# A change to a kernel

A Trainium2 kernel in raw Bass. Each change is traced through the code before it is run; then its result is given, and at the end why.

## The inputs

From the reference program:

~~~python
D_MODEL = 1024
BATCH = 1
SEQ = 512
DEPTH = 1
DEC_BATCH = 8
DEC_SEQ = 1
PAST_LEN = 2048
PAGE_SIZE = 128
HEAD_DIM = D_MODEL // 16
NSA_HEADS = 8
NSA_KV_HEADS = 2
NSA_GROUP = NSA_HEADS // NSA_KV_HEADS
MLSTM_HEADS = 4
POOL_GROUPS = 4
NSA_W = NSA_HEADS * HEAD_DIM
KV_W = NSA_KV_HEADS * HEAD_DIM
MLSTM_W = MLSTM_HEADS * HEAD_DIM
POOL_W = POOL_GROUPS * HEAD_DIM
MIX_W = NSA_W + MLSTM_W + POOL_W
IN_SPLITS = (NSA_W, 6 * KV_W, 3 * NSA_HEADS, 3 * MLSTM_W, 2 * MLSTM_HEADS, MLSTM_W, POOL_W)
IN_W = NSA_W + 6 * KV_W + 3 * NSA_HEADS + 3 * MLSTM_W + 2 * MLSTM_HEADS + MLSTM_W + POOL_W
CMP_STRIDE = 16
CMP_LEN = 2 * CMP_STRIDE
SLC_BLOCK = 64
SLC_RATIO = SLC_BLOCK // CMP_STRIDE
N_SEL = 16
WINDOW = 512
Q_BLOCK = 128
MLSTM_CHUNK = 64
POOL_WINDOWS = (2, 4, 8, 16)
POOL_STATE = 15
D_FF = 2816
FFN_CONV = 3
RMS_EPS = 1e-6
NEG = -1e30
FORCE = 1e6
kernel_name = 'hybrid_nsa_mlstm_pool_decoder_step'
~~~

The reference program's inputs, by name, type and shape:

~~~text
x_prompt: float32 [1, 512, 1024]
x_sample: float32 [8, 1, 1024]
cache_k: float32 [1, 160, 128, 2, 2, 64]
cache_v: float32 [1, 160, 128, 2, 2, 64]
cache_win_k: float32 [1, 8, 512, 2, 64]
cache_win_v: float32 [1, 8, 512, 2, 64]
state_mlstm_C: float32 [1, 8, 4, 64, 64]
state_mlstm_n: float32 [1, 8, 4, 64]
state_mlstm_m: float32 [1, 8, 4]
state_pool: float32 [1, 8, 15, 256]
state_ffn_conv: float32 [1, 8, 2, 5632]
page_table: int32 [8, 16]
c_prompt: float32 [1, 1024]
c_sample: float32 [8, 1024]
norm1_g: float32 [1, 1024]
norm2_g: float32 [1, 1024]
ada_w: float32 [1, 1024, 6144]
ada_b: float32 [1, 6144]
w_in: float32 [1, 1024, 2592]
nsa_cmp_pos: float32 [1, 2, 32, 64]
nsa_cmp_w: float32 [1, 2, 64, 64]
nsa_cmp_b: float32 [1, 2, 64]
mlstm_gate_b: float32 [1, 8]
pool_w: float32 [1, 4, 64, 64]
pool_scale: float32 [1, 256]
w_out: float32 [1, 1024, 1024]
ffn_w_up: float32 [1, 1024, 5632]
ffn_conv_w: float32 [1, 3, 5632]
ffn_conv_b: float32 [1, 5632]
ffn_w_down: float32 [1, 2816, 1024]
final_g: float32 [1024]
~~~

## The kernel

This version passes the check below. Parts that the changes do not touch are left out, as marked.

~~~python
from contextlib import ExitStack
import numpy as np
import concourse.bass as bass
from concourse import mybir
F32 = mybir.dt.float32
F32R = mybir.dt.float32r
I32 = mybir.dt.int32
ALU = mybir.AluOpType
ACT = mybir.ActivationFunctionType
AX = mybir.AxisListType.X
P = 128
D = 1024
KD = D // P
S = 512
NB = 8
T = S + NB
# ... lines 17 to 19 left out
NH = 8
PAGE = 128
NPG = 16
NPHYS = 160
HALF = NPG // 2
NCB = 127
NCP = S // 16 - 1
# ... lines 27 to 30 left out
SCALE = HD ** -0.5
# ... lines 32 to 43 left out
def _layout(parts):
    at, out = 0, {}
# ... lines 46 to 49 left out
PAR, NPAR = _layout([("g1", 8), ("g2", 8), ("gf", 8), ("ada_b", 48), ("conv_w", 132), ("conv_b", 44), ("pool_s", 2),
                     ("wpos", 64), ("bk", 1), ("gate_b", 1), ("igb", 1), ("fgb", 1), ("c", 72),
                     ("cw", 256), ("bv", 128), ("pw", 256), ("mn", 64), ("mm", 1)])
CON, NCON = _layout([("ident", 128), ("ones", 128), ("mean", 128), ("cq", 128), ("ct", 128), ("cadd", 124), ("cmul", 124),
# ... lines 54 to 67 left out
ITEMS = PART1 + PART2 + LATE
# ... lines 69 to 73 left out
def places():
    out = []
    for g in range(NSLOT):
        turn = (g - N_A) % (RAW + EXTRA)
        if g < EARLY:
            out.append(("early", g))
        elif g >= NMAIN:
            out.append(("early", g - NMAIN))
        elif N_A <= g < len(PART1) and turn >= RAW:
            out.append(("extra", turn - RAW))
        elif N_A <= g < len(PART1):
            out.append(("raw", (N_A + turn) % RAW))
        else:
            out.append(("raw", g % RAW))
    return out
TOKEN_ITEMS = [n for n, (kind, t, _) in enumerate(PART1) if kind == "in" and t >= N_FM]
PLACE = places()
BEFORE = [max((o for o in range(g) if PLACE[o] == PLACE[g]), default=None) for g in range(NSLOT)]
def events(first, last):
    soft = {9: "slc_exp", 18: "flip"}
    out, pend = [], []
    for n in range(first, last):
        kind, t, _ = PART1[n]
        out.append(("lin", n))
        out += pend
# ... lines 99 to 110 stand in the diff
            out += pend
            pend = []
    return out + pend
EVENTS_A, EVENTS_B = events(0, N_A), events(N_A, len(PART1))
def trunk_kernel(nc, xT, wst, par_d, con_d, hot_d, ltri_d, pt_d, cacheA, cacheV, winK, winV, mC, mst, plst, ffst,
                 o_y, o_fm, o_vn, o_st, o_snv, o_wk, o_wv, o_C, o_m, o_pool, o_sC, o_sn, o_sm, o_spool, o_ffp, o_ffs):
    with ExitStack() as ctx:
        def sb(name, shape, dt=F32):
            return ctx.enter_context(nc.sbuf_tensor(name, shape, dt))
        def sem(name):
            return ctx.enter_context(nc.semaphore(name))
        base = -(-nc.sbuf_base // 32) * 32
        arena = sb("arena", [P, 30210])
        def at(name, col, shape, dt=F32):
            return nc.alloc_sbuf_tensor_at(name, shape, dt, offset=base + 4 * col)
        mix = arena[:, 0:4160].rearrange("p (k n) -> p k n", k=KD)
        hR = at("hR", 4160, [P, 2, KD, T], F32R)
        fR = at("fR", 12480, [P, 2, FH, T], F32R)
        big = arena[:, 12480:27464]
        pT = big[:, 0:17 * T].rearrange("p (t n) -> p t n", t=17)
        pages = big[:, 17 * T:17 * T + 2 * HALF * 384].rearrange("p (s j n) -> p s j n", s=2, j=HALF)
        early = [v[:, g * D:(g + 1) * D] for v in (big, arena[:, 4160:12480]) for g in range(EARLY // 2)]
        extra = [arena[:, 4160 + at:4160 + at + D] for at in (1024, 2048, 6144)]
# ... lines 134 to 150 left out
        qs = sb("qs", [P, NB, NH])
        sall_all = sb("sall", [P, NPG * P + NB])
        sall = sall_all[0:64, :]
        scm = sb("scm", [64, P])
        vc = sb("vc", [P, NB, P])
        ptt = sb("ptt", [1, NB * NPG], I32)
        def lay(at, parts):
            out = []
            for n in parts:
# ... lines 160 to 166 stand in the diff
        sn, gN, cout, smr, cst = lay(27464, [1152, 96, 260, 214, 1024])
        gN = gN.rearrange("p (i n) -> p i n", i=ST)
        cout = cout.rearrange("p (h n) -> p h n", h=4)
        tmpv = cst
        KEEP = 4160
        ctmp, kN, wj, dt_, wk, hN, r36, mro, hot = lay(KEEP, [1024, 1024, 1280, 1024, 256, 1024, 512, 512, HOT])
        mrow = arena[:, KEEP + 7168:KEEP + 8192].rearrange("p (a n) -> p a n", a=2)
        kN = kN.rearrange("p (t i n) -> p t i n", t=2, i=ST)
        dt_ = dt_.rearrange("p (a n) -> p a n", a=2)
        wj = (wj, arena[:, 0:1280])
        wk = [v.rearrange("p (j n) -> p j n", j=ST) for v in (wk, arena[:, 1280:1536])]
        hN = hN.rearrange("p (i n) -> p i n", i=ST)
        lfo, zro, bro = sq[:, 0, 0:S], sq[:, 1, 0:S], rstd[:, 0:S]
        pr, prT = lay(KEEP, [2048, 2048])
        md, pc = arena[:, KEEP + 5120:KEEP + 6144], arena[:, KEEP + 7168:KEEP + 7168 + 32 * NCP]
        mds = arena[:, KEEP + 8192:KEEP + 8208]
# ... lines 183 to 187 left out
        zp = (arena[:, KEEP + 3072:KEEP + 3072 + 15 + S], arena[:, 1400:1400 + 15 + S])
        swin, ptS = lay(12480 + 17 * T + NB * S, [520, (NPG + ST + 3) * 64])
        rank, simp, sel = lay(0, [NSB * NSB, 136, 4 * 34])
# ... lines 191 to 195 left out
        yab, sil, ffst_t = lay(0, [2 * T, T, 704])
        ffo_s, ffo_p, zb = lay(23920, [704, 88, 2 * (T + 2)])
# ... lines 198 to 202 left out
        lateT = arena[:, 2264:2264 + D]
        kct = sb("kct", [P, P])
        pcT = sb("pcT", [P, 2, P])
        vcp = sb("vcp", [P, P])
        pooled = sb("pooled", [P, 2, P])
# ... lines 208 to 215 left out
        zsum = sb("zsum", [P, 2, NB])
        mout = sb("mout", [4, 2])
        mv = sb("mv", [P, 32])
        qc = sb("qc", [P, 16])
# ... lines 220 to 225 stand in the diff
        ssx = sb("ssx", [64, 16])
        ps = ctx.enter_context(nc.psum_tensor("ps", [P, 8, 512], F32))
        def con_(name, a=0, b=None, rows=P):
            at, n = CON[name]
            return con[0:rows, at + a:at + (n if b is None else b)]
        def par_(name, a=0, b=None, lo=0, hi=P):
            at, n = PAR[name]
            return par[lo:hi, at + a:at + (n if b is None else b)]
        ident = con_("ident")
# ... lines 235 to 249 left out
        cache_landed = [sem(f"cache_landed{i}") for i in range(2)]
        vcache_landed = [sem(f"vcache_landed{i}") for i in range(2)]
        win_landed, vwin_landed = sem("win_landed"), [sem(f"vwin_landed{i}") for i in range(2)]
        vmul_ready, vmul_used = sem("vmul_ready"), sem("vmul_used")
# ... lines 254 to 260 left out
        silu_exp, silu_ready = sem("silu_exp"), sem("silu_ready")
        xn_ready, h_sample = sem("xn_ready"), sem("h_sample")
        evac_act, evac_dve = sem("evac_act"), sem("evac_dve")
        qs_ready = sem("qs_ready")
        slc_scored, slc_evac = sem("slc_scored"), sem("slc_evac")
# ... lines 266 to 271 stand in the diff
                                                        sem("rt_evac"))
        act_step = sem("act_step")
        bc_evac = sem("bc_evac")
# ... lines 275 to 302 left out
        def raw_slot(g):
            kind, i = PLACE[g]
            return raw[:, i] if kind == "raw" else (early if kind == "early" else extra)[i].rearrange("p (k n) -> p k n", k=KD)
        def landed(g):
            kind, i = PLACE[g]
# ... lines 308 to 310 left out
        def raw_wait(eng, g):
            kind, i = PLACE[g]
# ... lines 313 to 321 left out
        OFF = [0, 512, 896, 1152]
        block = ctx.enter_context(nc.Block())
        @block.sync
        def _(sp):
# ... lines 326 to 336 left out
            def load_half(i):
                b, s = i // 2, i % 2
                if i >= 2:
                    sp.wait_ge(comp_done, i - 1)
                    sp.wait_ge(slc_scored, i - 1)
                for j, pg in enumerate(page_numbers(i)):
                    sp.dma_start(pages[:, s, j, :], cacheA[bass.ds(pg, 1), :, :].rearrange("a p n -> (a p) n"))\
                      .then_inc(cache_landed[s], 16)
# ... lines 345 to 356 left out
            sp.wait_ge(comp_done, 2 * NB)
# ... lines 358 to 448 left out
        def _(pool):
            G = nc.gpsimd
            pool.dma_start(ptt[:, :], pt_d).then_inc(table_landed, 16)
            nc.gpsimd.memset(qs[:, :, :], 0.0).then_inc(memset_done, 1)
            nc.gpsimd.memset(vm[:, :, :, HD:HD + 1], 1.0).then_inc(memset_done, 1)
# ... lines 454 to 466 stand in the diff
                ins.then_inc(pool_step, 1)
                pool.wait_ge(pool_step, chain[0])
            def pool_heads():
# ... lines 470 to 512 left out
        def _(pe):
            mm = nc.tensor.matmul
            def norm_sum(k):
                pe.wait_ge(sq_ready, k + 1)
                mm(ps[:, 4, 0:TH], con_("mean"), sq[:, k % 2, 0:TH], start=(k == 0), stop=(k == KD - 1))
                mm(ps[:, 5, 0:TH], con_("mean"), sq[:, k % 2, TH:T], start=(k == 0), stop=(k == KD - 1)).then_inc(sq_used, 1)
            def norm_total(n):
                pe.wait_ge(sum_ready, n * (KD - 1))
                mm(ps[:, 4, 0:TH], con_("mean"), rstd[:, 0:TH], start=True, stop=True)
                mm(ps[:, 5, 0:TH], con_("mean"), rstd[:, TH:T], start=True, stop=True).then_inc(total_done, 1)
            PASSES = [(0, 0), (0, 1), (1, 0)]
            def product(n):
                kind, t, chunks = ITEMS[n]
                a = 2 * (n % 2)
                if kind == "ada":
                    raw_wait(pe, n)
                    for k in range(KD):
                        last = mm(ps[strips[k % 4], a, 0:P], sc[:, k, :], raw_slot(n)[:, k, :], start=(k < 4), stop=(k >= 4))
                    last.then_inc(slot_done, 1)
                    return
                for j in range(chunks):
# ... lines 534 to 537 left out
                    if (kind, t) in (("in", 0), ("out", 0), ("up", 0)):
                        v = ("in", "out", "up").index(kind)
                        pe.wait_ge(h_hi, v * KD + j + 1)
                        pe.wait_ge(h_lo, v * KD + j + 1)
                    if kind in ("down0", "down1") and t == 0:
                        pe.wait_ge(f_lo, FH * (kind == "down1") + j + 1)
                    src = fR if kind[:4] == "down" else hR
                    for q, (wp, hp) in enumerate(PASSES):
                        for half in range(2):
                            last = mm(ps[:, a + half, 0:TH], wR[:, i % 2, wp, k, :], src[:, hp, j, half * TH:(half + 1) * TH],
                                      start=(j == 0 and q == 0), stop=(j == chunks - 1 and q == 2))
                    if k == KD - 1:
                        last.then_inc(slot_done, 1)
                    elif j == chunks - 1:
# ... lines 552 to 557 stand in the diff
            count = {"slc": 0, "turn": 0}
            def step(ev):
                if ev[0] == "lin":
                    n = ev[1]
# ... lines 562 to 571 left out
                elif ev[0] == "turn":
                    n = ev[1]
# ... lines 574 to 576 left out
                    mm(ps[:, 2 * (n % 2) + 1, 0:9], turned(n, count["turn"]), fold[:, 0:9], start=True, stop=True).then_inc(turn_done, 1)
                    count["turn"] += 1
                elif ev[0] == "tokens":
                    n = ev[1]
                    pe.wait_ge(evac_act, n + 1)
                    v = sq[:, n % 2, :]
                    for i in range(ST):
                        nc.tensor.transpose(ps[:, 2 * (n % 2), i * P:(i + 1) * P], v[:, i * P:(i + 1) * P], ident)
                    nc.tensor.transpose(ps[0:NB, 2 * (n % 2) + 1, 0:P], v[:, S:T], ident).then_inc(tokens_done, 1)
                elif ev[0] == "slc":
                    _, b, s = ev
                    pe.wait_ge(cache_landed[s], 16 * HALF * (b + 1))
                    pe.wait_ge(qs_ready, 1)
# ... lines 590 to 599 stand in the diff
                    for c in range(NPG):
                        nc.tensor.transpose(ps[:, 4 + c // 8, (c % 8) * 64:(c % 8 + 1) * 64], sall[:, c * P:(c + 1) * P],
                                            ident[0:64, 0:64])
                    for c in range(ST):
                        nc.tensor.transpose(ps[:, 6, c * 64:(c + 1) * 64], swin[0:64, c * P:(c + 1) * P], ident[0:64, 0:64])
                    nc.tensor.transpose(ps[0:NCB, 7, 0:64], scm[:, 0:NCB], ident[0:64, 0:64])
                    nc.tensor.transpose(ps[0:NB, 7, 64:128], sall[:, NPG * P:NPG * P + NB], ident[0:64, 0:64])
                    nc.tensor.transpose(ps[0:NB, 7, 128:192], swin[0:64, S:S + NB], ident[0:64, 0:64]).then_inc(spT_done, 1)
                elif ev[0] == "blocks":
                    b = ev[1]
# ... lines 610 to 624 stand in the diff
            pe.wait_ge(tokens_evac, len(TOKEN_ITEMS))
            pe.wait_ge(turn_evac, 16)
            pe.wait_ge(blocks_evac, NB)
            pe.wait_ge(cmp_evac, NB)
            pe.wait_ge(slc_evac, NE)
            for t in range(2):
                for i in range(ST):
                    last = nc.tensor.transpose(ps[:, 4 + t, i * P:(i + 1) * P], pT[:, T_MK + t, i * P:(i + 1) * P], ident)
            last.then_inc(kn_T, 1)
            for c, t in enumerate([T_MQ, T_MQ + 1, T_MK, T_MK + 1, T_G]):
                last = nc.tensor.transpose(ps[0:NB, c // 4, (c % 4) * P:(c % 4 + 1) * P], sT[:, t, :], ident)
            last.then_inc(sn_T, 1)
            for i in range(ST):
                last = nc.tensor.transpose(ps[:, 3, i * P:(i + 1) * P], pT[:, T_G, i * P:(i + 1) * P], ident)
            last.then_inc(g_T, 1)
            pe.wait_ge(pooled_ready, NB + 1)
            mm(ps[:, 6, 0:NCP], par_("cw", 0, P), pooled[:, 0, 0:NCP], start=True, stop=True)
            mm(ps[0:NCP, 6, P:2 * P], pooled[:, 1, 0:NCP], par_("cw", P, 2 * P), start=True, stop=False)
            mm(ps[0:NCP, 6, P:2 * P], con_("ones", 0, NCP, 1), par_("bv", hi=1), start=False, stop=True).then_inc(blocks_done, 1)
            def window_scores(q):
# ... lines 645 to 648 left out
                for j in range(4):
                    last = mm(ps[strips[j], 2, :], qs[:, 4 * q:4 * q + 4, :], kwin[:, 4 * q + j, :], start=True, stop=True)
                last.then_inc(wsc_done, 1)
            pe.wait_ge(sn_evac, 1)
            pe.wait_ge(blocks_evac, NB + 1)
            for c in range(4 * ST):
# ... lines 655 to 657 left out
                at = (c % 8) * 2 * NCP
                last = mm(ps[:, r // 2, at:at + 2 * NCP], pT[:, r, i * P:(i + 1) * P], kct[:, 64:64 + 2 * NCP],
# ... lines 660 to 663 left out
            for i in range(ST):
                last = nc.tensor.transpose(ps[:, 5, i * 36:(i + 1) * 36], r36[0:36, i * P:(i + 1) * P], ident[0:36, 0:36])
# ... lines 666 to 668 left out
            pe.wait_ge(blocks_evac, NB + 1)
            pe.wait_ge(hot_landed, 16)
            mm(ps[0:64, 6, 384:384 + NB], qs[:, :, :], sT[:, T_KS, :], start=True, stop=True)
            mm(ps[0:64, 6, 384 + NB:384 + 2 * NB], qs[:, :, :], sT[:, T_KW, :], start=True, stop=True).then_inc(snew_done, 1)
# ... lines 673 to 678 stand in the diff
                    pe.wait_ge(w_done, 4 * hh + 4)
                    if hh:
                        pe.wait_ge(num_evac, hh)
                for i in ((0, 1), (2,), (3,), ())[part]:
                    for j in range(i + 1):
                        at = OFF[j] + (i - j) * P
                        mm(ps[:, 6, i * 65:i * 65 + 65], wj[hh % 2][:, at:at + P], vm[:, j, hh, :], start=(j == 0), stop=(j == i))
                if part == 3:
                    for j in range(ST):
                        last = mm(ps[0:HD, 3, hh * 65:hh * 65 + 65], wk[hh % 2][:, j, :], vm[:, j, hh, :], start=(j == 0),
# ... lines 689 to 692 left out
            for q in range(21):
                if q < 16:
# ... lines 695 to 698 left out
                    mm(ps[:, 4 + q % 2, 0:S - j * P], pT[rows, T_MK + t, j * P:(j + 1) * P], pT[rows, T_MQ + t, j * P:S],
# ... lines 700 to 702 left out
                if q == 14:
                    pe.wait_ge(imp_in, 1)
                    pe.wait_ge(bc_evac, 4)
                    mm(ps[0:64, 7, 0:NCB], con_("grp", rows=64), scm[:, 0:NCB], start=True, stop=True).then_inc(imp_done, 1)
# ... lines 707 to 733 left out
            def flip(u):
# ... lines 735 to 745 left out
                nc.tensor.transpose(ps[0:NCP, 6, 0:P], pc[:, u, 0:NCP], ident).then_inc(t_done, 1)
            def values(u):
# ... lines 748 to 760 left out
                mm(out, vcp[0:NCP, rows], pcT[0:NCP, u % 2, :], start=False, stop=True).then_inc(pv_done, 1)
# ... lines 762 to 808 left out
        def _(act):
            A = nc.scalar.activation
            chain = [0]
            def link(ins):
                chain[0] += 1
                ins.then_inc(act_step, 1)
                act.wait_ge(act_step, chain[0])
# ... lines 816 to 823 left out
            def hi(i):
# ... lines 825 to 828 left out
                A(wR[:, i % 2, 0, :, :], raw[:, g % RAW, :, :], ACT.Identity).then_inc(hi_ready, 1)
            def normed(n, shift):
                act.wait_ge(h_sample, n + 1)
                A(hR[:, 0, :, S:T], sc2[:, :, 0:NB], ACT.Identity).then_inc(hs_hi, 1)
                for k in range(KD):
                    act.wait_ge(xn_ready, n * KD + k + 1)
# ... lines 835 to 840 stand in the diff
            act.wait_ge(var_ready, 1)
            A(rstd[:, :], rstd[:, :], ACT.Sqrt).then_inc(root_ready, 1)
            count = {"slc": 0, "ada": 0, "turn": 0}
            def step(ev):
                if ev[0] == "turn":
                    act.wait_ge(turn_done, count["turn"] + 1)
                    t = PART1[ev[1]][1]
                    A(mod[:, t, :], ps[:, 2 * (ev[1] % 2) + 1, 0:9], ACT.Identity, bias=par_("ada_b", t, t + 1)).then_inc(turn_evac, 1)
# ... lines 849 to 854 left out
                if ev[0] == "lin":
                    n = ev[1]
                    kind, t, _ = PART1[n]
                    if kind == "in" and n < SPLIT[-1] and SPLIT.index(n) + 1 < N_IN:
                        hi(SPLIT.index(n) + 1)
                    item_ready(act, n)
                    if kind == "ada":
# ... lines 862 to 865 left out
                        A(turned(n, count["ada"]), ps[:, 2 * (n % 2), 0:P], ACT.Identity).then_inc(evac_act, 1)
# ... lines 867 to 870 left out
                    if t < N_FM:
                        A(sT[:, t, :], two[:, 1, TH - NB:TH], ACT.Identity, scale=scale)
                        A(pT[:, t, :].rearrange("p (a n) -> p a n", a=2), two, ACT.Identity, scale=scale).then_inc(evac_act, 1)
                    else:
                        if TOKEN_ITEMS.index(n) >= 2:
                            act.wait_ge(tokens_done, TOKEN_ITEMS.index(n) - 1)
                        A(sq[:, n % 2, :].rearrange("p (a n) -> p a n", a=2), two, ACT.Identity).then_inc(evac_act, 1)
                    if t == 3:
                        act.wait_ge(evac_act, n + 1)
                        act.wait_ge(memset_done, 2)
                        for hh in range(NH):
                            rows = hr[hh // G]
                            last = A(qs[rows, :, hh], sT[rows, hh % G, :], ACT.Identity)
                        last.then_inc(qs_ready, 1)
                elif ev[0] == "tokens":
                    n = ev[1]
# ... lines 887 to 889 left out
                    A(sn[0:NB, c * P:(c + 1) * P], ps[0:NB, 2 * (n % 2) + 1, 0:P], ACT.Identity)
                    one = ps[:, 2 * (n % 2), :]
                    if t < T_MV:
                        A(vn[:, :, (t - T_VS) * P:(t - T_VS + 1) * P], one.rearrange("p (i n) -> p i n", i=ST),
                          ACT.Identity).then_inc(tokens_evac, 1)
                    else:
                        if t == T_MV:
                            act.wait_ge(memset_done, 2)
                        v = one.rearrange("p (i a d) -> p i a d", i=ST, a=2)
                        A(vm[:, :, 2 * (t - T_MV):2 * (t - T_MV) + 2, 0:HD], v, ACT.Identity).then_inc(tokens_evac, 1)
                elif ev[0] == "slc":
# ... lines 901 to 931 stand in the diff
            last.then_inc(kn_evac, 1)
            act.wait_ge(sn_T, 1)
            A(sn[0:NB, 0:512], ps[0:NB, 0, :], ACT.Identity)
            last = A(sn[0:NB, 6 * P:7 * P], ps[0:NB, 1, 0:P], ACT.Identity)
# ... lines 936 to 938 left out
            act.wait_ge(blocks_done, NB + 1)
            for g in range(2):
                A(kct[hr[g], 64 + g * NCP:64 + (g + 1) * NCP], ps[hr[g], 6, 0:NCP], ACT.Identity, bias=par_("bk", lo=hr[g].start, hi=hr[g].stop))
            A(vcp[0:NCP, :], ps[0:NCP, 6, P:2 * P], ACT.Identity).then_inc(blocks_evac, 1)
            act.wait_ge(az_ready, 1)
            link(A(lfo[0:4, :], lfo[0:4, :], ACT.Exp, scale=-1.0))
            A(lfo[0:4, :], lfo[0:4, :], ACT.Ln, bias=1.0).then_inc(ln_ready, 1)
            for q in range(2):
                act.wait_ge(wsc_done, q + 1)
                A(sst[:, q * S:(q + 1) * S], ps[:, 2, :], ACT.Identity).then_inc(wsc_evac, 1)
                act.wait_ge(wsc_evac, q + 1)
                for j in range(4):
                    b = 4 * q + j
                    act.dma_start(swin[8 * b:8 * b + 8, 0:S], sst[40 * j:40 * j + 8, q * S:(q + 1) * S]).then_inc(w_moved[j], 16)
            act.wait_ge(r_T, 1)
            r4 = ps[:, 5, 0:ST * 36].rearrange("p (i n) -> p i n", i=ST)
            A(rT[:, :, :], r4, ACT.Identity)
            A(enm[:, :, :], r4[:, :, 32:36], ACT.Exp, scale=-1.0).then_inc(rt_evac, 1)
            act.wait_ge(rt_evac, 1)
            for q in range(16):
# ... lines 959 to 961 left out
                for head in ([0] if q == 0 else [hh + 1] if j == 2 and hh < 3 else []):
                    act.wait_ge(bc_done, head + 1)
                    A(mrow[:, head % 2, :], ps[:, 7, :], ACT.Identity).then_inc(bc_evac, 1)
# ... lines 965 to 970 left out
                if q == 11:
# ... lines 972 to 974 left out
                    A(scm[:, 0:NCB], scm[:, 0:NCB], ACT.Exp, bias=ssx[:, 1:2], scale=SCALE, accum_out=ssx[:, 2:3]).then_inc(sx_out, 1)
                if q == 13:
                    act.wait_ge(sx_in, 2)
                    A(swin[0:64, 0:T], swin[0:64, 0:T], ACT.Exp, bias=ssx[:, 4:5], scale=SCALE, accum_out=ssx[:, 5:6]).then_inc(sx_out, 1)
                if q == 14:
                    act.wait_ge(saz_ready, 1)
                    link(A(mv[:, 4:5], mv[:, 4:5], ACT.Exp, scale=-1.0))
                    A(mv[:, 4:5], mv[:, 4:5], ACT.Ln, bias=1.0).then_inc(sln_ready, 1)
# ... lines 983 to 997 left out
            for u in range(NU + 1):
                if u < NU:
# ... lines 1000 to 1003 left out
                    for r in range(2):
                        last = A(pr[:, u % 2, r, 0:(i + 1) * P], ps[:, 2 * (u % 2) + r, 0:(i + 1) * P], ACT.Exp,
                                 bias=nmx[:, u % 2, r:r + 1], scale=SCALE, accum_out=sm[:, u % 2, r:r + 1])
                    last.then_inc(p_exp, 1)
                if u >= 1:
# ... lines 1009 to 1013 left out
                    A(prT[:, v % 2, 0, 0:n], ps[:, 4, 0:n], ACT.Identity).then_inc(pt_act, 1)
            N2 = len(PART1)
            for k in range(KD):
                if k == 0:
                    act.wait_ge(mix_ready, 1)
                A(hR[:, 0, k, :], mix[:, k, :], ACT.Identity).then_inc(h_hi, 1)
            nhi = N_IN + 2
            for m, (kind, t, _) in enumerate(PART2):
# ... lines 1022 to 1030 left out
                if kind == "out":
                    act.wait_ge(x_ready, t + 1)
                    squares(1, t)
                    if t == KD - 1:
# ... lines 1035 to 1038 left out
                        A(lateT.rearrange("p (a n) -> p a n", a=2), ps[:, 6:8, :], ACT.Identity).then_inc(late_evac, 1)
                elif kind == "up":
# ... lines 1041 to 1048 left out
                    A(yab[:, b, :], zb[:, b, 2:T + 2], ACT.Identity, bias=par_("conv_b", t, t + 1),
                      scale=par_("conv_w", 3 * t + 2, 3 * t + 3)).then_inc(y_ready, 1)
# ... lines 1051 to 1055 left out
                    else:
# ... lines 1057 to 1059 left out
                        A(fR[:, 0, j % FH, :], yab[:, 1, :], ACT.Identity).then_inc(f_hi, 1)
# ... lines 1061 to 1066 left out
        def _(dve):
            V = nc.vector
            chain = [0]
            def link(ins):
                chain[0] += 1
                ins.then_inc(dve_step, 1)
                dve.wait_ge(dve_step, chain[0])
# ... lines 1074 to 1085 left out
            def normed(n, gain, scale, shift):
                link(V.scalar_tensor_tensor(ab[:, :, :], mod[:, scale:scale + KD, :], 1.0,
                                            par_(gain).unsqueeze(2).broadcast_to([P, KD, 9]), ALU.add, ALU.mult))
                link(V.tensor_tensor(sc2[:, :, 0:NB], x[:, :, S:T], rstd[:, S:T].unsqueeze(1).broadcast_to([P, KD, NB]), ALU.mult))
                link(V.tensor_tensor(sc2[:, :, 0:NB], sc2[:, :, 0:NB], ab[:, :, 1:9], ALU.mult))
                V.tensor_tensor(sc2[:, :, 0:NB], sc2[:, :, 0:NB], mod[:, shift:shift + KD, 1:9], ALU.add).then_inc(h_sample, 1)
                for k in range(KD + 1):
# ... lines 1093 to 1098 left out
                    else:
                        dve.wait_ge(h_hi, n * 2 * KD + k)
                        V.scalar_tensor_tensor(hR[:, 1, k - 1, 0:S], sq[:, (k - 1) % 2, 0:S], mod[:, shift + k - 1, 0:1],
                                               hR[:, 0, k - 1, 0:S].bitcast(F32), ALU.add, ALU.subtract)\
                            .then_inc(h_lo, 1)
# ... lines 1104 to 1120 stand in the diff
                        w = par_("wpos", 32 * kv + 16 * half, 32 * kv + 16 * half + 16).unsqueeze(1).broadcast_to([P, S // 16, 16])
                        o = tmp[:, 0:S].rearrange("p (n j) -> p n j", j=16)
# ... lines 1123 to 1145 stand in the diff
            dve.wait_ge(blocks_done, NB)
            dve.wait_ge(cmp_evac, NB)
            link(V.memset(kct[:, 64:64 + 2 * NCP], 0.0))
            V.tensor_tensor(pooled[:, :, 0:NCP], poolA[:, :, 0:NCP], poolB[:, :, 1:NCP + 1], ALU.add).then_inc(pooled_ready, 1)
            dve.wait_ge(pooled_ready, NB + 1)
# ... lines 1151 to 1153 left out
            link(V.tensor_scalar(r36[0:4, :], pT[0:4, T_G, 0:S], par_("gate_b", hi=4), None, ALU.add))
            link(V.tensor_scalar(bro[0:4, :], pT[32:36, T_G, 0:S], par_("gate_b", lo=32, hi=36), None, ALU.add))
# ... lines 1156 to 1171 left out
            def head_result(hh):
# ... lines 1173 to 1178 left out
                V.tensor_tensor(hN[:, :, hh * HD:(hh + 1) * HD], num[:, :, 0:HD], d4[:, 4:8].unsqueeze(2).broadcast_to([P, ST, HD]),
                                ALU.mult).then_inc(num_evac, 1)
                dve.wait_ge(num_evac, hh + 1)
            def samples_cmp_max():
                link(V.tensor_reduce(ssx[:, 0:1], scm[:, 0:NCB], AX, ALU.max))
                V.tensor_scalar(ssx[:, 1:2], ssx[:, 0:1], -SCALE, None, ALU.mult).then_inc(sx_in, 1)
            def samples_cmp_weights():
# ... lines 1186 to 1189 left out
                link(V.reciprocal(ssx[:, 9:10], ssx[:, 2:3]))
                V.tensor_scalar(scm[:, 0:NCB], scm[:, 0:NCB], ssx[:, 9:10], None, ALU.mult).then_inc(imp_in, 1)
                windows_moved(dve)
                link(V.memset(swin[0:64, 0:1], NEG))
# ... lines 1194 to 1200 stand in the diff
            def samples_gates():
                dve.wait_ge(rows_moved, 16 * 48)
                dve.wait_ge(rec_landed, 32)
                link(V.tensor_tensor(mv[:, 0:1], smr[:, 144:145], par_("igb"), ALU.add))
                link(V.tensor_tensor(mv[:, 1:2], smr[:, 145:146], par_("fgb"), ALU.add))
                V.scalar_tensor_tensor(mv[:, 4:5], mv[:, 1:2], -1.0, mv[:, 1:2], ALU.mult, ALU.max).then_inc(saz_ready, 1)
            def samples_decay():
                dve.wait_ge(sln_ready, 1)
                link(V.scalar_tensor_tensor(mv[:, 1:2], mv[:, 1:2], 0.0, mv[:, 4:5], ALU.min, ALU.subtract))
                link(V.tensor_tensor(mv[:, 2:3], mv[:, 1:2], par_("mm"), ALU.add))
# ... lines 1211 to 1285 left out
            V.tensor_scalar(ssx[:, 7:8], ssx[:, 6:7], -SCALE, None, ALU.mult).then_inc(sx_in, 1)
# ... lines 1287 to 1391 left out
            def residual(m, gate, done):
                kind, t, _ = PART2[m]
# ... lines 1394 to 1407 left out
            for m, (kind, t, _) in enumerate(PART2):
# ... lines 1409 to 1421 left out
                elif kind == "up":
# ... lines 1423 to 1433 left out
                    if b == 0:
                        last.then_inc(silu_in, 1)
                        dve.wait_ge(silu_out, j + 1)
                        dve.sem_inc(y_used, 1)
                    else:
# ... lines 1439 to 1443 left out
                        dve.sem_inc(y_used, 1)
# ... lines 1445 to 1457 left out
def _constants():
    c = np.zeros((P, NCON), np.float32)
    def put(name, a, rows=P):
        at, n = CON[name]
# ... lines 1462 to 1494 left out
def _params(w):
    p = np.zeros((P, NPAR), np.float32)
    def put(name, a, rows=slice(0, P)):
        at, n = PAR[name]
# ... lines 1499 to 1507 left out
    wpos = np.asarray(w["nsa_cmp_pos"])[0].transpose(2, 0, 1)
# ... lines 1509 to 1519 left out
    cw = np.zeros((P, 2, P), np.float32)
# ... lines 1521 to 1529 left out
    put("mm", np.tile(np.asarray(w["state_mlstm_m"])[0].T.reshape(32, 1), (4, 1)))
# ... lines 1531 to 1593 left out
~~~

## The check

Each version is built for the chip and then run in the instruction-level simulator with its race detector on. The run must end, and the outputs must be finite and agree with the reference within bounds. A version can fail by a data race, a semaphore race, a deadlock, NaN or inf, wrong values, a read of memory that it has not written, or a refusal by the build. The simulator fills memory that was never written with NaN and refuses most reads of bytes that still belong to an earlier tile. The race detector takes semaphore waits and drains, with what follows from them, as order. Queue order serves between TensorE's matmuls and transposes, except in the row-tile case below; on another engine it does not order a compute instruction's write after an earlier compute instruction's read, whatever the distance. It also counts as data races, when nothing orders them, two engines on one PSUM bank and 32-partition quadrant, reads included; two matmuls from different row tiles of one tiling mode into one bank and quadrant; and two Pool instructions in which different Q7 cores both read or both write the same 16 partitions, the cores being counted from each operand's start partition. A wait on an engine's compute instruction covers its earlier compute instructions. Most reads of SBUF or PSUM bytes last written under another tensor's name are refused, padding included.

## Change 1, to the kernel above

~~~diff
--- before.py
+++ after.py
@@ -99,12 +99,17 @@
         pend = [("turn", n)] if kind == "ada" else []
         if n - N_A in soft:
             out.append(("soft", soft[n - N_A]))
+        if (kind, t) == ("in", 3):
+            pend.append(("q",))
         if kind == "in" and 4 <= t < 4 + 2 * NB:
             b = (t - 4) // 2
             out.append(("slc", b, t % 2))
             if t % 2:
-                out.append(("blocks", b))
                 pend.append(("cmp", b))
+                if b:
+                    out.append(("blocks", b - 1))
+            if (b, t % 2) == (NB - 1, 1):
+                pend.append(("blocks", b))
         if kind == "in" and t >= N_FM:
             pend.append(("tokens", n))
         if n == 15:
@@ -160,7 +165,9 @@
                 out.append(arena[:, at:at + n])
                 at += n
             return out
-        tmp, poolA, poolB, sst, modn = lay(0, [1024, 256, 256, 2176, 256])
+        qw, poolA, poolB, scs, modn, sst = lay(0, [17 * P - 112, P, P, 2 * P, 256, 1024])
+        tmp = qw[:, 0:S]
+        scs = scs.rearrange("p (a n) -> p a n", a=2)
         poolA = poolA.rearrange("p (k n) -> p k n", k=2)
         poolB = poolB.rearrange("p (k n) -> p k n", k=2)
         modn = modn.rearrange("p (a n) -> p a n", a=2)
@@ -220,6 +227,7 @@
         shh = sb("shh", [P, 16])
         hs8 = sall_all[64:64 + NB, 0:4 * HD]
         fold = sb("fold", [P, 32])
+        place = arena[:, 28712:28896]
         strips = [slice(32 * j, 32 * j + 32) for j in range(4)]
         emos = sb("emos", [P, 2, NB])
         sg = sb("sg", [64, 4])
@@ -266,6 +274,8 @@
         comp_done, pooled_ready = sem("comp_done"), sem("pooled_ready")
         blocks_done, blocks_evac = sem("blocks_done"), sem("blocks_evac")
         cmp_scored, cmp_evac, sst_moved = sem("cmp_scored"), sem("cmp_evac"), sem("sst_moved")
+        cwT_done, cwT_evac, wq_done, qw_ready, scm_ready = (sem("cwT_done"), sem("cwT_evac"), sem("wq_done"), sem("qw_ready"),
+                                                            sem("scm_ready"))
         kn_T, sn_T, g_T, kn_evac, sn_evac, g_exp = (sem("kn_T"), sem("sn_T"), sem("g_T"), sem("kn_evac"),
                                                     sem("sn_evac"), sem("g_exp"))
         az_ready, ln_ready, rows_ready, r_T, rt_evac = (sem("az_ready"), sem("ln_ready"), sem("rows_ready"), sem("r_T"),
@@ -454,13 +464,12 @@
             def value_products(h):
                 b, s = h // 2, h % 2
                 pool.wait_ge(cache_landed[s], 16 * HALF * (b + 1))
-                for w in range(2):
-                    if h or w:
-                        pool.wait_ge(vmul_used, 2 * h + w)
-                    nc.gpsimd.tensor_tensor(tmpv.rearrange("p (a n j) -> p a n j", a=HALF, j=16),
-                                            pages[:, s, :, 2 * P:3 * P].rearrange("p a (n j) -> p a n j", j=16),
-                                            par_("wpos", 32 + 16 * w, 48 + 16 * w).unsqueeze(1).unsqueeze(1).broadcast_to([P, HALF, 8, 16]),
-                                            ALU.mult).then_inc(vmul_ready, 1)
+                if h:
+                    pool.wait_ge(vmul_used, h)
+                nc.gpsimd.tensor_tensor(tmpv.rearrange("p (a n j) -> p a n j", a=HALF, j=16),
+                                        pages[:, s, :, 2 * P:3 * P].rearrange("p a (n j) -> p a n j", j=16),
+                                        par_("wpos", 32, 48).unsqueeze(1).unsqueeze(1).broadcast_to([P, HALF, 8, 16]),
+                                        ALU.mult).then_inc(vmul_ready, 1)
             chain = [0]
             def link(ins):
                 chain[0] += 1
@@ -552,6 +561,7 @@
                         last.then_inc(item_done, 1)
             pe.wait_ge(con_landed, 16)
             pe.wait_ge(par_landed, 16)
+            nc.tensor.transpose(ps[:, 6, 0:P], par_("cw", 0, P), ident).then_inc(cwT_done, 1)
             for k in range(KD):
                 norm_sum(k)
             pe.wait_ge(silu_ready, 1)
@@ -590,10 +600,22 @@
                     if count["slc"]:
                         pe.wait_ge(slc_evac, count["slc"])
                     count["slc"] += 1
-                    for j in range(2):
-                        last = mm(ps[0:NH, 6 + j, :].rearrange("p (j n) -> p j n", j=4), qs[:, b, :],
-                                  pages[:, s, 4 * j:4 * j + 4, P:2 * P], start=True, stop=True)
+                    for j in range(4):
+                        mm(ps[strips[j], 6, s * 256:s * 256 + 256].rearrange("p (a n) -> p a n", a=2), qs[:, b // 4 * 4:b // 4 * 4 + 4, :],
+                           pages[:, s, 2 * j:2 * j + 2, P:2 * P], start=True, stop=True)
+                    pe.wait_ge(qw_ready, 1)
+                    if b:
+                        pe.wait_ge(cmp_evac, b)
+                    for j in range(16):
+                        at = b % 2 * P + s * 64
+                        last = mm(ps[strips[j % 4], 4, at:at + 64].rearrange("p (a n) -> p a n", a=HALF),
+                                  qw[:, j * P + b * 16:j * P + b * 16 + 32], pages[:, s, :, j:P:16], start=(j < 4), stop=(j >= 12))
                     last.then_inc(slc_scored, 1)
+                elif ev == ("q",):
+                    pe.wait_ge(qs_ready, 1)
+                    pe.wait_ge(cwT_evac, 1)
+                    mm(ps[:, 4, 256:256 + 64], kct[:, 0:P], qs[:, :, :], start=True, stop=True)
+                    mm(ps[0:64, 4, 320:321], qs[:, :, :], par_("bk"), start=True, stop=True).then_inc(wq_done, 1)
                 elif ev == ("soft", "flip"):
                     pe.wait_ge(mmix_ready, 1)
                     pe.wait_ge(sp_ready, 1)
@@ -610,15 +632,15 @@
                     pe.wait_ge(pooled_ready, b + 1)
                     if b:
                         pe.wait_ge(blocks_evac, b)
-                        pe.wait_ge(cmp_evac, b)
-                    mm(ps[:, 4, 0:NCB], par_("cw", 0, P), pooled[:, 0, 0:NCB], start=True, stop=True)
-                    mm(ps[0:NCB, 5, 0:P], pooled[:, 1, 0:NCB], par_("cw", P, 2 * P), start=True, stop=False)
+                    mm(ps[0:NCB, 5, 0:P], pooled[:, b % 2, 0:NCB], par_("cw", P, 2 * P), start=True, stop=False)
                     mm(ps[0:NCB, 5, 0:P], con_("ones", 0, NCB, 1), par_("bv", hi=1), start=False, stop=True)\
                         .then_inc(blocks_done, 1)
                 elif ev[0] == "cmp":
                     b = ev[1]
-                    pe.wait_ge(blocks_evac, b + 1)
-                    mm(ps[0:NH, 4, 0:NCB], qs[:, b, :], kct[:, 0:NCB], start=True, stop=True).then_inc(cmp_scored, 1)
+                    pe.wait_ge(cmp_evac, b + 1)
+                    mm(ps[0:64, 7, 0:NCB], place[:, 56 - 8 * b:120 - 8 * b], scs[:, b % 2, 0:NCB], start=(b == 0), stop=False)
+                    mm(ps[0:64, 7, 0:NCB], place[:, 120 - 8 * b:184 - 8 * b], scs[:, b % 2, 1:NCB + 1], start=False, stop=(b == NB - 1))\
+                        .then_inc(cmp_scored, 1)
             for ev in EVENTS_A:
                 step(ev)
             pe.wait_ge(evac_act, N_A)
@@ -673,6 +695,8 @@
             def row_broadcast(hh):
                 if hh:
                     pe.wait_ge(bc_evac, hh)
+                else:
+                    pe.wait_ge(scm_ready, 1)
                 mm(ps[:, 7, :], hot[0:4, hh * P:(hh + 1) * P], mro[0:4, :], start=True, stop=True).then_inc(bc_done, 1)
             def head_sums(hh, part):
                 if part == 0:
@@ -835,6 +859,8 @@
                     A(hR[:, 0, k, 0:S], sq[:, k % 2, 0:S], ACT.Identity, bias=mod[:, shift + k, 0:1]).then_inc(h_hi, 1)
             act.wait_ge(par_landed, 16)
             A(sc2[:, :, :], par_("c").rearrange("p (k n) -> p k n", k=KD), ACT.Exp, scale=-1.0).then_inc(silu_exp, 1)
+            act.wait_ge(cwT_done, 1)
+            A(kct[:, 0:P], ps[:, 6, 0:P], ACT.Identity).then_inc(cwT_evac, 1)
             for k in range(KD):
                 act.wait_ge(x_landed, 16 * KD)
                 squares(0, k)
@@ -901,31 +927,32 @@
                     _, b, s = ev
                     count["slc"] += 1
                     act.wait_ge(slc_scored, count["slc"])
-                    if b and s == 0:
-                        act.wait_ge(sst_moved, 32 * b)
-                    for j in range(2):
-                        at = (2 * s + j) * 512
-                        last = A(sst[0:NH, at:at + 512], ps[0:NH, 6 + j, :], ACT.Identity)
-                    last.then_inc(slc_evac, 1)
+                    if b >= 2 and s == 0:
+                        act.wait_ge(sst_moved, 64 * (b - 1))
+                    at = b % 2 * S + s * 256
+                    A(sst[:, at:at + 256], ps[:, 6, s * 256:s * 256 + 256], ACT.Identity).then_inc(slc_evac, 1)
+                    if s:
+                        if b >= 2:
+                            act.wait_ge(cmp_scored, b - 1)
+                        A(scs[:, b % 2, :], ps[:, 4, b % 2 * P:b % 2 * P + P], ACT.Identity).then_inc(cmp_evac, 1)
+                        act.wait_ge(slc_evac, 2 * b + 2)
+                        for j in range(4):
+                            r = 32 * j + b % 4 * 8
+                            act.dma_start(sall[8 * b:8 * b + 8, 0:2048].rearrange("p (s j n) -> p s j n", s=2, j=4)[:, :, j, :],
+                                          sst[r:r + 8, b % 2 * S:b % 2 * S + S].rearrange("p (s n) -> p s n", s=2)).then_inc(sst_moved, 16)
                 elif ev[0] == "blocks":
                     act.wait_ge(blocks_done, ev[1] + 1)
-                    A(kct[:, 0:NCB], ps[:, 4, 0:NCB], ACT.Identity, bias=par_("bk"))
                     A(vc[0:NCB, ev[1], :], ps[0:NCB, 5, 0:P], ACT.Identity).then_inc(blocks_evac, 1)
-                elif ev[0] == "cmp":
-                    b = ev[1]
-                    act.wait_ge(cmp_scored, b + 1)
-                    A(sst[0:NH, 2048:2048 + NCB], ps[0:NH, 4, 0:NCB], ACT.Identity).then_inc(cmp_evac, 1)
-                    act.wait_ge(cmp_evac, b + 1)
-                    act.wait_ge(slc_evac, 2 * b + 2)
-                    act.dma_start(sall[8 * b:8 * b + 8, 0:2048], sst[0:NH, 0:2048]).then_inc(sst_moved, 16)
-                    act.dma_start(scm[8 * b:8 * b + 8, 0:NCB], sst[0:NH, 2048:2048 + NCB]).then_inc(sst_moved, 16)
+                elif ev == ("cmp", NB - 1):
+                    act.wait_ge(cmp_scored, NB)
+                    A(scm[:, 0:NCB], ps[0:64, 7, 0:NCB], ACT.Identity, bias=ssx[:, 14:15]).then_inc(scm_ready, 1)
                 elif ev == ("soft", "slc_exp"):
                     act.wait_ge(sx_in, 3)
                     A(sall[:, :], sall[:, :], ACT.Exp, bias=ssx[:, 7:8], scale=SCALE, accum_out=ssx[:, 8:9]).then_inc(sx_out, 1)
             for ev in EVENTS_A:
                 step(ev)
             act.wait_ge(kn_T, 1)
-            act.wait_ge(sst_moved, 32 * NB)
+            act.wait_ge(sst_moved, 64 * NB)
             act.wait_ge(pooled_ready, NB + 1)
             for t in range(2):
                 last = A(kN[:, t, :, :], ps[:, 4 + t, :].rearrange("p (i n) -> p i n", i=ST), ACT.Identity)
@@ -1104,17 +1131,25 @@
                         dve.wait_ge(h_lo, n * 2 * KD + k)
             def half_sums(h):
                 b, s = h // 2, h % 2
-                dve.wait_ge(cache_landed[s], 16 * HALF * (b + 1))
-                for w, dst in enumerate((poolA, poolB)):
-                    ww = par_("wpos", 16 * w, 16 * w + 16).unsqueeze(1).unsqueeze(1).broadcast_to([P, HALF, 8, 16])
-                    link(V.tensor_tensor(tmp.rearrange("p (a n j) -> p a n j", a=HALF, j=16),
-                                         pages[:, s, :, 0:P].rearrange("p a (n j) -> p a n j", j=16), ww, ALU.mult))
-                    link(V.tensor_reduce(dst[:, 0, 64 * s:64 * s + 64], tmp.rearrange("p (n j) -> p n j", j=16), AX, ALU.add))
-                    dve.wait_ge(vmul_ready, 2 * h + w + 1)
-                    V.tensor_reduce(dst[:, 1, 64 * s:64 * s + 64], tmpv.rearrange("p (n j) -> p n j", j=16), AX, ALU.add)\
-                        .then_inc(vmul_used, 1)
-                dve.wait_ge(vmul_used, 2 * h + 2)
-                dve.sem_inc(comp_done, 1)
+                dve.wait_ge(vmul_ready, h + 1)
+                V.tensor_reduce(poolA.rearrange("p k n -> p (k n)")[:, 64 * s:64 * s + 64], tmpv.rearrange("p (n j) -> p n j", j=16),
+                                AX, ALU.add).then_inc(vmul_used, 1)
+                v = pages[:, s, :, 2 * P:3 * P].rearrange("p a (n j) -> p a n j", j=16)
+                link(V.tensor_tensor(v, v, par_("wpos", 48, 64).unsqueeze(1).unsqueeze(1).broadcast_to([P, HALF, 8, 16]), ALU.mult))
+                V.tensor_reduce(poolB.rearrange("p k n -> p (k n)")[:, 64 * s:64 * s + 64].rearrange("p (a n) -> p a n", a=HALF), v,
+                                AX, ALU.add).then_inc(comp_done, 1)
+                dve.wait_ge(comp_done, h + 1)
+                dve.wait_ge(vmul_used, h + 1)
+            def sample_query():
+                dve.wait_ge(wq_done, 1)
+                wq = ps[:, 4, 256:320].rearrange("p (b h) -> p b h", b=NB).unsqueeze(1).broadcast_to([P, 16, NB, NH])
+                q4 = qw[:, 0:16 * P].rearrange("p (j b w h) -> p j b w h", j=16, b=NB, w=2)
+                V.memset(qw[:, 16 * P:16 * P + 16], 0.0)
+                V.tensor_copy(ssx[:, 14:15], ps[0:64, 4, 320:321])
+                for w in range(2):
+                    c = par_("wpos", 16 * w, 16 * w + 16).unsqueeze(2).unsqueeze(2).broadcast_to([P, 16, NB, NH])
+                    last = V.tensor_tensor(q4[:, :, :, w, :], wq, c, ALU.mult)
+                last.then_inc(qw_ready, 1)
             def prompt_sums():
                 for kv, src in enumerate((pT[:, T_KC, 0:S], pT[:, T_VC, 0:S])):
                     for half, dst in enumerate((poolA, poolB)):
@@ -1123,23 +1158,28 @@
                         link(V.tensor_tensor(o, src.rearrange("p (n j) -> p n j", j=16), w, ALU.mult))
                         link(V.tensor_reduce(dst[:, kv, 0:S // 16], o, AX, ALU.add))
             link(V.memset(sc[:, :, :], 0.0))
+            link(V.memset(place[:, :], 0.0))
             dve.wait_ge(silu_exp, 1)
             link(V.tensor_scalar(sc2[:, :, :], sc2[:, :, :], 1.0, None, ALU.add))
             link(V.reciprocal(sc2[:, :, :], sc2[:, :, :]))
             dve.wait_ge(con_landed, 16)
-            V.tensor_reduce(fold[:, :], ident.rearrange("p (j c) -> p c j", j=4), AX, ALU.add)
+            link(V.tensor_reduce(fold[:, :], ident.rearrange("p (j c) -> p c j", j=4), AX, ALU.add))
+            V.tensor_copy(place[:, 56:64], fold[:, 0:8])
+            V.tensor_copy(place[:, 120:128], fold[:, 8:16])
             V.tensor_tensor(sc[:, :, 0:9], sc2[:, :, :], par_("c").rearrange("p (k n) -> p k n", k=KD), ALU.mult).then_inc(silu_ready, 1)
             root(0)
             half_sums(0)
             dve.wait_ge(turn_evac, 16)
             dve.wait_ge(x_landed, 16 * KD)
             normed(0, "g1", 8, 0)
+            sample_query()
             for b in range(NB):
                 for h in range(2 * b + (b == 0), 2 * b + 2):
                     half_sums(h)
-                if b:
-                    dve.wait_ge(blocks_done, b)
-                V.tensor_tensor(pooled[:, :, 0:NCB], poolA[:, :, 0:NCB], poolB[:, :, 1:NCB + 1], ALU.add).then_inc(pooled_ready, 1)
+                if b >= 2:
+                    dve.wait_ge(blocks_done, b - 1)
+                V.tensor_tensor(pooled[:, b % 2, 0:NCB], poolA.rearrange("p k n -> p (k n)")[:, 0:NCB],
+                                poolB.rearrange("p k n -> p (k n)")[:, 1:NCB + 1], ALU.add).then_inc(pooled_ready, 1)
                 dve.wait_ge(pooled_ready, b + 1)
             dve.wait_ge(evac_act, N_A)
             prompt_sums()
@@ -1194,7 +1234,8 @@
                 link(V.tensor_reduce(ssx[:, 3:4], swin[0:64, 0:T], AX, ALU.max))
                 V.tensor_scalar(ssx[:, 4:5], ssx[:, 3:4], -SCALE, None, ALU.mult).then_inc(sx_in, 1)
             dve.wait_ge(snew_done, 1)
-            dve.wait_ge(sst_moved, 32 * NB)
+            dve.wait_ge(sst_moved, 64 * NB)
+            dve.wait_ge(scm_ready, 1)
             link(V.tensor_tensor(sall[:, NPG * P:NPG * P + NB], ps[0:64, 6, 384:384 + NB], con_("newm", rows=64), ALU.add))
             link(V.tensor_tensor(swin[0:64, S:T], ps[0:64, 6, 384 + NB:384 + 2 * NB], con_("newm", rows=64), ALU.add))
             q_, k_, v_ = smr[:, 0:64], smr[:, 64:128], smr[:, 128:144]
~~~

### Trace

1. The hunks in order.
- `events`: adds `("q",)` after in-tile 3. `blocks` lags one b, and the last one is put in `pend`.
- `lay(0,…)`: qw at 0, poolA 2064, poolB 2192, scs 2320, modn 2576, sst 2832 to 3856.
- `place` is arena columns 28712:28896. Five semaphores are new.
- Pool: one value product per half.
- PE: transposes cw into bank 6. `slc` writes four strips of banks 6 and 4. `q` uses bank 4, `blocks` bank 5, `cmp` accumulates in bank 7. `row_broadcast` gets a wait.
- ACT: evacuates kct early, evacuates sst and scs per half, issues four DMAs per b on `sst_moved`, and writes scm directly.
- DVE: in-place products in `half_sums`, `sample_query`, `place` set up, `pooled` double-buffered, new waits.

2. Event order. For in-tile 3, `pend` becomes `[("q",)]`. At the next item the code emits `lin`, then `pend`, then `slc`, so `q` precedes slc(0,0) if tile 4 follows. `cmp(0)` follows the next `lin`. blocks(0) follows slc(1,1), and blocks(7) comes last from `pend`. ACT has no branch for `("q",)` in the printed lines and falls through.

3. Shapes of the new score products. `qw` holds 16·128+16 = 2064 columns = 17·128−112. The slice `j*P+b*16 : +32` for j=15, b=7 ends at 2064, and columns 2048:2064 are zeroed by the memset. Rows 0 to 7 carry w=0, rows 8 to 15 carry w=1, and the rest is finite surplus. `pages[:, s, :, j:P:16]` gives 8×8 = 64 columns, and two halves fill 128. Each strip gets start at j<4 and stop at j≥12. The strips are column tiles of one row tile, so they share bank 4 in separate quadrants.

4. Does `place` pick the right rows? Columns 56:64 hold fold 0:8 and columns 120:128 hold fold 8:16. At b=0 the slices 56:120 and 120:184 put them at local 0. At b=7 the slices 0:64 and 64:128 put them at local 56. Neither slice catches the other block. The second product uses scs columns 1:128, the n+1 shift. Both copies follow a linked memset and a linked fold, and `silu_ready` covers them for PE.

5. Algebra of wq: kct holds cw transposed, so kct.T @ qs = cw @ qs, and its product with pooled matches the old order. The bk term arrives as ssx column 14 and is used as ACT bias. No fault there.

6. Bank 7 accumulation: start only at b=0. slc no longer writes bank 7, and products and tokens use banks 0 to 3. The next printed writer in that phase, `row_broadcast(0)`, waits on `scm_ready`. Bank 4: DVE's reads end before `qw_ready`, which PE awaits. ACT's read of b ends before PE's `cmp_evac, b` wait at the next b. Bank 6: the transpose is evacuated before `cwT_evac`, which `q` awaits.

7. In-place write of the value pages: Pool reads them, and DVE waits `vmul_ready, h + 1`, which also carries Pool's `cache_landed` wait. The reload waits `comp_done, i - 1`, now raised by the last reduce. For i=2 that is half 0. `tmpv` is rewritten only after `vmul_used, h`. Closed.

8. Could `sample_query` deadlock? It holds half_sums(1) until in-tile 3 is evacuated. value_products(2) needs a reload behind `slc_scored ≥ 1`, so it already came after tile 4. value_products(1) needs half 1's pages landed and `vmul_used` 1, from half_sums(0). No cycle shows. `pooled` at b=2 waits `blocks_done` 1, raised by blocks(0) after slc(1,1), which needs only halves up to 3, and half 3 needs `comp_done` 2.

9. scs: ACT at b=2 waits `cmp_scored` 1, raised by cmp(0). One engine increments it in order, so the count identifies the event.

10. sst double buffer. At (b,1) ACT issues four DMAs, each `.then_inc(sst_moved, 16)`, reading `sst[r:r+8, b%2*S:…]`. The reuse wait is `if b >= 2 and s == 0: act.wait_ge(sst_moved, 64 * (b - 1))`. By hand:
- b=0: four DMAs issued (64 in all), no wait.
- b=1: no wait, since b<2. Four more are issued (128 outstanding or landed).
- b=2, s=0: the wait is for 64, yet eight DMAs may be in flight on this one semaphore.

11. Can b=1's increments meet that wait? Nothing between b=0's and b=1's issue waits on `sst_moved`. The waits on `slc_scored` and `slc_evac` do not concern DMA completion. The Trainium skill (DMA: Bandwidth & Descriptors) states that completion is not FIFO per issuing engine, and that two DMAs in flight sharing a semaphore let the later one's increments fill the earlier one's count. It asks for one semaphore per in-flight slot. So 64 can be reached by parts of both groups while a b=0 DMA still reads sst columns 0:512.

12. Consequence: ACT then overwrites `sst[:, 0:256]` for b=2, bytes that b=0's DMAs may still read. The old code waited `32 * b`, the whole of what had been issued, so its count was unambiguous. Middle trip b=4: wait 192, issued 256, the same ambiguity. b=7: wait 384, issued 448. The final `64 * NB` is a full total and is sound. `cache_landed` keeps one semaphore per slot; `sst_moved` does not.

13. Other places: sst now reaches 3856, inside mix chunks 5 to 7, during window staging. The lines that write those chunks are left out, so nothing is claimed. Hidden waits on the old `vmul_used` or `sst_moved` totals cannot be seen either.

14. Ranking. The values and PSUM use trace cleanly. The earliest fault is the wait for 64 at b=2, which different DMA increments can meet, present in the structure on every schedule. The sst overwrite is its data-race consequence. The forecast is that the detector reports a semaphore race on `sst_moved`.

Verdict before the run: it fails with a semaphore race (chance of passing: 12 in 100).

### Result

The version failed with a semaphore race.

~~~text
SemaphoreRace: Activation (I-9807) waits for semaphore $173 sst_moved >= 64, which can be met by Activation (I-9771) (incremented it to 16), Activation (I-9772) (incremented it to 32), Activation (I-9773) (incremented it to 48), Activation (I-9774) (incremented it to 64) and also by Activation (I-9793) (incremented it to 80), Activation (I-9794) (incremented it to 96), Activation (I-9795) (incremented it to 112), Activation (I-9796) (incremented it to 128): on hardware the wait may pass after either.
~~~

## Trying a fix

Steps 10 and 11 found it. In the message the waiter I-9807 is the `b == 2` wait for 64; I-9771 to I-9774 are the four DMAs of b=0 (16 to 64), I-9793 to I-9796 those of b=1 (80 to 128). A repair must count each half of `sst` separately.

~~~diff
--- before.py
+++ after.py
@@ -274,5 +274,5 @@
         comp_done, pooled_ready = sem("comp_done"), sem("pooled_ready")
         blocks_done, blocks_evac = sem("blocks_done"), sem("blocks_evac")
-        cmp_scored, cmp_evac, sst_moved = sem("cmp_scored"), sem("cmp_evac"), sem("sst_moved")
+        cmp_scored, cmp_evac, sst_moved = sem("cmp_scored"), sem("cmp_evac"), [sem(f"sst_moved{i}") for i in range(2)]
         cwT_done, cwT_evac, wq_done, qw_ready, scm_ready = (sem("cwT_done"), sem("cwT_evac"), sem("wq_done"), sem("qw_ready"),
                                                             sem("scm_ready"))
@@ -929,5 +929,5 @@
                     act.wait_ge(slc_scored, count["slc"])
                     if b >= 2 and s == 0:
-                        act.wait_ge(sst_moved, 64 * (b - 1))
+                        act.wait_ge(sst_moved[b % 2], 64 * (b // 2))
                     at = b % 2 * S + s * 256
                     A(sst[:, at:at + 256], ps[:, 6, s * 256:s * 256 + 256], ACT.Identity).then_inc(slc_evac, 1)
@@ -940,5 +940,5 @@
                             r = 32 * j + b % 4 * 8
                             act.dma_start(sall[8 * b:8 * b + 8, 0:2048].rearrange("p (s j n) -> p s j n", s=2, j=4)[:, :, j, :],
-                                          sst[r:r + 8, b % 2 * S:b % 2 * S + S].rearrange("p (s n) -> p s n", s=2)).then_inc(sst_moved, 16)
+                                          sst[r:r + 8, b % 2 * S:b % 2 * S + S].rearrange("p (s n) -> p s n", s=2)).then_inc(sst_moved[b % 2], 16)
                 elif ev[0] == "blocks":
                     act.wait_ge(blocks_done, ev[1] + 1)
@@ -953,5 +953,6 @@
                 step(ev)
             act.wait_ge(kn_T, 1)
-            act.wait_ge(sst_moved, 64 * NB)
+            for i in range(2):
+                act.wait_ge(sst_moved[i], 32 * NB)
             act.wait_ge(pooled_ready, NB + 1)
             for t in range(2):
@@ -1235,5 +1236,6 @@
                 V.tensor_scalar(ssx[:, 4:5], ssx[:, 3:4], -SCALE, None, ALU.mult).then_inc(sx_in, 1)
             dve.wait_ge(snew_done, 1)
-            dve.wait_ge(sst_moved, 64 * NB)
+            for i in range(2):
+                dve.wait_ge(sst_moved[i], 32 * NB)
             dve.wait_ge(scm_ready, 1)
             link(V.tensor_tensor(sall[:, NPG * P:NPG * P + NB], ps[0:64, 6, 384:384 + NB], con_("newm", rows=64), ALU.add))
~~~

Before the wait at b, its semaphore has received exactly b // 2 groups of four DMAs, so 64 * (b // 2) is everything issued on it; the next group is issued after the wait. Each final wait asks for 256, four groups of 64. One semaphore more is allocated, which likely still fits. A left-out use of `sst_moved` would break on the list, and a fault in the hidden window or mix lines may now show. Both look less likely than a pass. Chance of passing: 77 in 100.

The patched version passed the check.

The pass confirms that the per-slot counts end the race and that the final totals of 256 are reached; the patched version was not run on a chip. The patch cures the fault and keeps the double-buffered `sst`, at the price of one semaphore. The forecast guessed that a left-out use of `sst_moved` was unlikely; the run met none. The printed lines show no other place to mend. The two final waits were not tested alone. The words above that a repair must count each half of `sst` separately say too much: a wait for `64 * b` on the one semaphore asks for all that was issued before it and also has one meaning, but it makes ACT wait for the newer group too.

## Why change 1 failed

The Trainium skill (DMA: Bandwidth & Descriptors) supplies the rule: completion is not FIFO per issuing engine, so a newer transfer's increments can fill the count meant for an older one on the same semaphore. Where an increment that the wait does not count could stand in for one that it counts, as here, it is safe only when it is ordered after the wait or after the increments that the wait counts. The increments of b=1 are ordered after neither. On a chip the early pass would let ACT overwrite `sst` columns that b=0's DMAs may still read, so harm is possible (not run).

The trace in hindsight. The forecast was right. Steps 10 and 11 decided it: the wait for 64 at b=2 with 128 issued, and the later group able to fill the count. Recounted: 2064 columns for `qw`, 3856 as the end of `sst`, 192 against 256 at b=4, 384 against 448 at b=7. Step 1 is false in one point: ACT evacuates `sst` per half, but `scs` only once per b, under `if s:`. That did not bear on the verdict. Step 2 rested on a condition, "if tile 4 follows", and step 13 on left-out lines. The patched version keeps the `sst` layout and passes in the simulator, which closes the doubt about `mix` for the checker only.

To carry over. When a staging buffer filled by ACT and emptied by DMAs becomes double-buffered and its reuse wait drops from everything issued to one group less, check whether the newer group's increments on the same semaphore can meet that wait. If nothing orders them after the wait or after the counted increments, give each in-flight slot its own semaphore, or wait again for everything issued.
